# A change to a kernel

A Trainium2 kernel in Tile. Each change is traced through the code before it is run; then its result is given, and at the end why.

## The inputs

From the reference program:

~~~python
D_MODEL = 1024
BATCH = 1
SEQ = 512
DEPTH = 2
N_META = 16
BLOCK = 128
WINDOW = 128
ATT_HEADS = 8
ATT_KV_HEADS = 2
HEAD_DIM = 64
SSM_HEADS = 16
SSM_HEAD_DIM = 64
SSM_INNER = SSM_HEADS * SSM_HEAD_DIM
SSM_GROUPS = 2
SSM_STATE = 64
SSM_CONV = 4
CONF_DIM = D_MODEL
CONF_KERNEL = 31
D_FF = 4 * D_MODEL
EPS = 1e-6
LN_EPS = 1e-5
Q_W = ATT_HEADS * HEAD_DIM
KV_W = ATT_KV_HEADS * HEAD_DIM
BC_W = SSM_GROUPS * SSM_STATE
XBC_W = SSM_INNER + 2 * BC_W
S_Q = Q_W
S_K = S_Q + KV_W
S_V = S_K + KV_W
S_Z = S_V + SSM_INNER
S_XBC = S_Z + XBC_W
IN_W = S_XBC + SSM_HEADS
MIX_W = Q_W + SSM_INNER
N_EVEN = (DEPTH + 1) // 2
N_ODD = DEPTH // 2
FRONT_PAD = BLOCK - N_META
kernel_name = "hybrid_swa_ssd_conformer_trunk"
~~~

The reference program's inputs, by name, type and shape:

~~~text
x: float32 [1, 512, 1024]
meta_tokens: float32 [16, 1024]
mix_norm_even: float32 [1, 1024]
w_in: float32 [1, 1024, 3088]
ssm_conv_w: float32 [1, 4, 1280]
ssm_conv_b: float32 [1, 1280]
dt_bias: float32 [1, 16]
a_log: float32 [1, 16]
d_skip: float32 [1, 16]
ssm_norm_w: float32 [1, 1024]
q_norm: float32 [1, 64]
k_norm: float32 [1, 64]
sinks: float32 [1, 8]
w_out: float32 [1, 1536, 1024]
mix_norm_odd: float32 [1, 1024]
pw1_w: float32 [1, 1024, 2048]
pw1_b: float32 [1, 2048]
dw_w: float32 [1, 31, 1024]
dw_b: float32 [1, 1024]
ln_g: float32 [1, 1024]
ln_b: float32 [1, 1024]
pw2_w: float32 [1, 1024, 1024]
pw2_b: float32 [1, 1024]
mlp_norm: float32 [2, 1024]
w_up: float32 [2, 1024, 4096]
w_down: float32 [2, 4096, 1024]
~~~

## The kernel

This version passes the check below. Parts that the changes do not touch are left out, as marked.

~~~python
from collections import deque
from contextlib import ExitStack
import numpy as np
import concourse.bass as bass
import concourse.tile as tile
from concourse import mybir
from concourse._compat import with_exitstack
F32 = mybir.dt.float32
F32R = mybir.dt.float32r
BF16 = mybir.dt.bfloat16
AF = mybir.ActivationFunctionType
ALU = mybir.AluOpType
# ... lines 13 to 17 left out
T = SEQ + NM
# ... lines 19 to 22 left out
STREAM = ((0, 272), (272, 256))
# ... lines 24 to 37 left out
LATE = 600.0
class Op:
    __slots__ = ("ways", "out", "inp", "lat", "late", "table", "dep")
    def __init__(self, ways, out, inp, lat=0.0, late=0.0, table=0):
        self.ways, self.out, self.inp, self.lat, self.late, self.table, self.dep = ways, out, inp, lat, late, table, 0.0
class Sched:
# ... lines 44 to 51 left out
        self.done = set()
# ... lines 53 to 56 left out
    def part(self, ap):
        t = ap.tensor
        m = self.mem.get(t.name)
        if m is None:
            n = 1
            for x in t.shape[1:]:
                n *= x
            m = self.mem[t.name] = (np.zeros((2, 4, n)), [0.0])
        pat = ap.ap
        n = m[0].shape[2]
        ps = pat[0][0] or n
        p0, f0 = divmod(ap.offset, ps)
        q0, q1 = p0 // 32, (p0 + pat[0][1] + 31) // 32
        a = m[0][:, q0:q1, f0:]
        st = a.strides
        return np.lib.stride_tricks.as_strided(a, a.shape[:2] + tuple(x[1] for x in pat[1:]),
                                               st[:2] + tuple(8 * x[0] for x in pat[1:])), m[1]
# ... lines 74 to 84 left out
    def start(self, op, way):
        e, ns, _, port = way[:4]
# ... lines 87 to 115 left out
    def take(self, pool, shape, dtype, tag, bufs, name):
        slots = self.slots.setdefault((id(pool), tag), [])
        if len(slots) < bufs:
            slots.append([None, 0.0, f"{tag}_{len(slots)}", 0])
            slot = slots[-1]
        else:
            free = [x for x in slots if x[0] is None]
            if not free:
                return None
            slot = min(free, key=lambda x: x[1])
        t = pool.tile(list(shape), dtype, tag=slot[2], bufs=1, name=name)
        slot[0], slot[3] = t.tensor.name, 0
        n = 1
        for x in shape[1:]:
            n *= x
        self.mem[slot[0]] = (np.zeros((2, 4, n)), [slot[1]])
        self.home[slot[0]] = slot
        return t
    def drop(self, *tiles):
        for t in tiles:
            name = t.tensor.name
            slot = self.home.pop(name)
            slot[:2] = None, float(self.mem.pop(name)[0].max()) + SEM
    def spawn(self, gen, prio, name):
        self.threads.append([gen, prio, None, None, 0, name])
    def step(self):
# ... lines 142 to 168 left out
        for th in self.threads:
# ... lines 170 to 178 left out
            key = (t, p, th[4])
# ... lines 180 to 190 left out
def trunk(ctx: ExitStack, tc: tile.TileContext, h0, vecs, cmat, atab, atab0, w_in, w_dt, w_out,
          w_up, w_dn, w_p1, w_p2, out):
    nc = tc.nc
    S = Sched()
    spawn, drop = S.spawn, S.drop
# ... lines 196 to 206 left out
    def TT(o, a, b, op, pool=False):
        n = cols(o)
        ways = [("V", 1.04 * n + 145, lambda: nc.vector.tensor_tensor(o, a, b, op=op), sb(a) and sb(b))]
        if pool:
            ways.append(("G", 2.17 * n + 170, lambda: nc.gpsimd.tensor_tensor(o, a, b, op=op), True))
        return Op(ways, [o], [a, b])
    def STT(o, a, s, b, op0, op1):
        return Op([("V", 1.04 * cols(o) + (145 if isinstance(s, float) else 206),
                    lambda: nc.vector.scalar_tensor_tensor(o, a, s, b, op0=op0, op1=op1), sb(a) and sb(b))],
                  [o], aps(a, s, b))
    def TS(o, a, s1, s2, op0, op1=None):
        kw = {} if op1 is None else {"op1": op1}
        fast = sb(o) and sb(a)
        return Op([("V", 0.52 * cols(o) + 210 if fast else 1.04 * cols(o) + 165,
                    lambda: nc.vector.tensor_scalar(o, a, s1, s2, op0=op0, **kw), fast)], [o], aps(a, s1, s2))
    def VEC(ns, fn, o, *inp, port=False):
        return Op([("V", ns, fn, port)], o if isinstance(o, list) else [o], list(inp))
    def ACT(o, a, f, scale=None, bias=None, accum=None):
        kw = {k: v for k, v in (("scale", scale), ("bias", bias), ("accum_out", accum)) if v is not None}
        ns = 0.836 * cols(o) + 192 + (95 if aps(scale, bias) else 0) + (200 if accum is not None else 0)
        return Op([("A", ns, lambda: nc.scalar.activation(o, a, f, **kw), False)], aps(o, accum), aps(a, scale, bias),
                  table=TABLE.get(f, 0))
    def CP(o, a):
        return Op([("A", 0.836 * cols(o) + 192, lambda: nc.scalar.copy(o, a), False)], [o], [a])
    def VCP(o, a):
        return Op([("V", 1.04 * cols(o) + 150, lambda: nc.vector.tensor_copy(o, a), sb(o) and sb(a))], [o], [a])
# ... lines 233 to 237 left out
    def load(o, a, kb):
        S.part(o)
        return DMA(o, a, kb)
    def MM(ms, late=0.0):
# ... lines 242 to 248 left out
        def go():
# ... lines 250 to 252 left out
    def TR(ts, late=LATE):
        def go():
            for o, a, i in ts:
                nc.tensor.transpose(o, a, i)
        return Op([("P", 100.0 * len(ts), go, False)], [t[0] for t in ts], [t[1] for t in ts], lat=190.0, late=late)
    def BM(*ms):
        return MM(ms, LATE)
    def take(pool, shape, dtype, tag, bufs, name=None):
        name = nm(name or tag)
        return lambda: S.take(pool, shape, dtype, tag, bufs, name)
    const = ctx.enter_context(tc.tile_pool(name="const", bufs=1))
    keep = ctx.enter_context(tc.tile_pool(name="keep", bufs=1))
    tmp = ctx.enter_context(tc.tile_pool(name="tmp", bufs=1))
    ps = ctx.enter_context(tc.tile_pool(name="ps", bufs=1, space=bass.MemoryType.PSUM))
    BANKS = {"mm": 3, "bg": 3, "at": 2}
    def bank(tag, name):
        return take(ps, [128, 512], F32, tag, BANKS[tag], name)
    wide = [0]
    def pmm(name):
        def f():
            t = bank("mm", name)()
            if t is None and sum(x[3] for x in S.slots.get((id(ps), "bg"), ()) if x[0]) < wide[0]:
                t = bank("bg", name)()
                if t is not None:
                    S.home[t.tensor.name][3] = 1
            return t
        return f
    wm = ctx.enter_context(tc.tile_pool(name="wm", bufs=1, side="right"))
    mx = ExitStack()
    mp = mx.enter_context(tc.tile_pool(name="mp", bufs=1, side="right"))
# ... lines 283 to 290 left out
    ident, mle, mgt, ones = cm[:, 0:128], cm[:, 128:256], cm[:, 256:384], cm[:, 384:512]
    heads, pair, mean = cm[:, 512:520], cm[:, 520:522], cm[:, 522:650]
    def V(name, i=0, n=1):
        return vec[:, _V[name] + i:_V[name] + i + n]
    plan = []
# ... lines 296 to 301 left out
    turn = deque(["wm"])
    def expect(srcs, tot, lead=0, cut=0):
        def pieces(src, k, end):
            while k < end:
                pool = turn[0]
                turn.rotate(-1)
                m = min(SIZE[pool], tot - k)
                plan.append((pool, src[:, k:k + m], m))
                k += m
            return k
        ks = [pieces(src, 0, cut) for src in srcs[:lead]]
        for src, k in zip(srcs, ks):
            pieces(src, k, tot)
        for src in srcs[lead:]:
            pieces(src, 0, tot)
# ... lines 317 to 331 left out
    def th_cast():
        i = 0
        while True:
# ... lines 335 to 337 left out
            pool, _, n = plan[i]
# ... lines 339 to 343 left out
    def th_low():
        i = 0
        while True:
# ... lines 347 to 349 left out
            pool, _, n = plan[i]
# ... lines 351 to 362 left out
    def piece():
        i = at_piece[0]
        at_piece[0] += 1
        yield lambda: i in ready
        hi, lo = ready.pop(i)
        return hi, lo, plan[i][2]
    def done_with(hi, lo):
        drop(hi, lo)
        used[0] += 1
    def products(p, pc, k0, ks, tot, x, w0=0, when=None):
        hi, lo, _ = pc
        xh, xl, c0, w = x
        for k in ks:
            if when is not None:
                yield lambda: when(k)
            yield MM([(p[:, :w], hi[:, k - k0], xh[:, k - w0, c0:c0 + w], k == 0, False),
                      (p[:, :w], hi[:, k - k0], xl[:, k - w0, c0:c0 + w], False, False)])
        for k in ks:
            yield MM([(p[:, :w], lo[:, k - k0], xh[:, k - w0, c0:c0 + w], False, k == tot - 1)])
    def dense(name, nts, tot, xs, evac, lead=0, cut=0, when=None):
        nts = list(nts)
        held = []
        for part in range(2 if lead else 0):
# ... lines 386 to 408 left out
        for n in nts[lead:]:
            pcs = []
            for s, x in enumerate(xs):
                p = yield pmm(name)
                k, i = 0, 0
                while k < tot:
                    if s == 0:
                        pcs.append((yield from piece()))
                    pc = pcs[i]
# ... lines 418 to 423 left out
    def small(shape, tag, bufs=1):
        return tmp.tile(shape, F32, tag=tag, bufs=bufs, name=nm(tag))
# ... lines 426 to 432 left out
    rb = [keep.tile([128, 272], F32, name=f"rb{s}") for s in range(2)]
    acc = [keep.tile([128, 272], F32, name=f"acc{s}") for s in range(2)]
    def row_norm(s, a, blocks, eps, key, stay=False):
# ... lines 436 to 454 left out
    done = S.done
    def par(gens, prio, name):
        left = [0]
        def run(g):
            yield from g
            left[0] -= 1
        for g in gens:
            left[0] += 1
            spawn(run(g), prio, name)
        yield lambda: left[0] == 0
    def after(*names):
        return lambda: all(n in done for n in names)
    def sumsq(a, x, first, begun, pool=False, at=None):
# ... lines 468 to 481 left out
    xc = [K(f"kh{s}", F32, f"xc{s}")() for s in range(2)]
# ... lines 483 to 486 left out
    def th_enter(s):
        n = STREAM[s][1]
        def one_(k):
            g = V("g_mix", k)
            hk = hin[s][:, k, :n]
# ... lines 492 to 495 left out
        yield from par([one_(k) for k in range(8)], 2 * s, "enter")
# ... lines 497 to 506 left out
        yield from par([one_(k) for k in range(8)], 1 + 2 * s, "norm")
# ... lines 508 to 554 left out
        yield ACT(e, e, AF.Exp, scale=-1.0)
# ... lines 556 to 580 left out
    oh = mp.tile([128, 4, T], F32R, name="oh")
    ol = mp.tile([128, 4, T], F32R, name="ol")
# ... lines 583 to 625 left out
    def th_silu():
# ... lines 627 to 635 left out
        for s, k in ((0, 0), (0, 4), (1, 0), (1, 4)):
# ... lines 637 to 639 left out
            done.add(f"z{s}{k // 4}")
    vspread = mt.tile([128, 4, 128], F32, name="vspread")
    def th_values(vf):
        for c in range(5):
            t0, bw = blk(c)
            pt = yield bank("at", "vt")
            yield TR([(pt[:bw, :128], vf[:, t0:t0 + bw], ident)])
            yield CP(vtok[:bw, c], pt[:bw, :128])
# ... lines 648 to 650 left out
        p = yield bank("at", "spread")
        e = e[0:16, 0:128]
        yield VCP(e.rearrange("p (h k) -> p h k", h=8), ident[0:16, 0:16].unsqueeze(1).to_broadcast([16, 8, 16]))
        yield BM((p[:, 0:128], e, vtok[0:16, 0], True, True))
        for g in range(2):
            for i in range(4):
                yield ACT(vspread[:, i, 64 * g:64 * g + 64], p[:, 64 * g:64 * g + 64], AF.Copy,
                          scale=heads[:, 4 * g + i:4 * g + i + 1])
        drop(p, e)
        done.add("values")
    qns = mp.tile([128, 1], F32, name="qns")
    nsink = mp.tile([128, 8], F32, name="nsink")
    at = mp.tile([128, 8, 288], BF16, name="at")
    at0 = mp.tile([16, 8, 16], F32, name="at0")
    def th_qk_norm():
        yield after("const")
        p = yield bank("bg", "qk_a")
        for i in range(5):
            yield lambda: (W_K if i == 0 else W_Q + i - 1) in conv4
            sq = yield scq("sqk", i % 2)
            yield ACT(sq, kf if i == 0 else qf[:, i - 1], AF.Square)
            for c in range(5):
                t0, w = blk(c)
                yield BM((p[:w, c * 10 + 2 * i:c * 10 + 2 * i + 2], sq[:, t0:t0 + w], pair, True, True))
            drop(sq)
        v, r, t = (small([128, 5, 10], f"qk{x}") for x in "vrt")
        yield VEC(100, lambda: nc.vector.memset(v[:, 0], 1.0), v[:, 0])
        yield TS(v[0:16, 0], p[0:16, 0:10], 1.0 / HD, 1e-6, ALU.mult, ALU.add)
        yield TS(v[:, 1:], p[:, 10:50].rearrange("p (c h) -> p c h", c=4), 1.0 / HD, 1e-6, ALU.mult, ALU.add)
        drop(p)
        yield from rsqrt(r, t, v)
        for s in range(2):
            c0, n = STREAM[s]
            def spread_back(i):
                q = yield bank("at", "qk_b")
                for c in BLOCKS[s]:
                    t0, w = blk(c)
                    yield BM(*((q[64 * j:64 * j + 64, t0 - c0:t0 - c0 + w], r[0:w, c, 2 * i + j:2 * i + j + 1].to_broadcast([w, 64]),
                                ident[0:w, 0:w], True, True) for j in range(2)))
                d = (kf if i == 0 else qf[:, i - 1])[:, c0:c0 + n]
                yield STT(d, d, V("kn") if i == 0 else qns, q[:, :n], ALU.mult, ALU.mult)
                drop(q)
            yield from par([spread_back(i) for i in range(5)], 2, "qk")
            if s == 0:
                spawn(th_att(), 2, "att")
            done.add(f"qk{s}")
    def o_out(p, g, c):
# ... lines 698 to 700 left out
        yield CP(oh[q0:q0 + 64, :, t0:t0 + w], pv)
        yield TT(ol[q0:q0 + 64, :, t0:t0 + w], pv, oh[q0:q0 + 64, :, t0:t0 + w].bitcast(F32), ALU.subtract)
    def att0():
        pg = []
        for g in range(2):
            pg.append((yield bank("at", "att0")))
        yield BM(*((pg[hh // 4][0:16, hh % 4 * 16:hh % 4 * 16 + 16], qf[64 * (hh // 4):64 * (hh // 4) + 64, hh % 4, 0:16],
# ... lines 708 to 715 left out
        yield VEC(300, lambda: nc.vector.reduce_max(m, s, axis=AX.X), m, s)
        yield STT(m, m, -1.0, nsink[0:16], ALU.mult, ALU.min)
        yield TT(s, s, m.unsqueeze(2).to_broadcast([16, 8, 16]), ALU.add)
        yield ACT(s, s, AF.Exp)
        yield TT(e, m, nsink[0:16], ALU.subtract)
        yield ACT(e, e, AF.Exp)
        yield VEC(300, lambda: nc.vector.reduce_sum(d, s, axis=AX.X), d, s)
        yield TT(d, d, e, ALU.add)
        yield VEC(150, lambda: nc.vector.reciprocal(d, d), d, d)
        yield TT(s, s, d.unsqueeze(2).to_broadcast([16, 8, 16]), ALU.mult)
        p = yield bank("at", "att0")
        yield TR([(p[0:16, hh * 16:hh * 16 + 16], s[:, hh], ident[0:16, 0:16]) for hh in range(8)])
        pt = mt.tile([16, 128], F32, name="a0p")
        yield CP(pt, p[0:16, 0:128])
        drop(p)
        yield after("values")
        for g in range(2):
            p = yield bank("at", "att0")
            yield BM((p[64 * g:64 * g + 64, 0:64], vtok[0:16, 0, 64 * g:64 * g + 64], pt[:, 64 * g:64 * g + 64], True, True))
            yield from o_out(p, g, 0)
            drop(p)
        done.add("att0")
    def att(c):
        t0, w = blk(c)
        nk = 144 if c == 1 else 272
        m0, n0, parts = (128, 0, (c,)) if c == 1 else (0, 16, (c - 1, c))
        n1 = n0 + 128 * len(parts)
        if c == 2:
            kc = kf[:, 0:272]
        else:
            kc = mt.tile([128, 272], F32, tag="kc", bufs=1, name=nm("kc"))
            if c == 1:
                yield CP(kc[:, 0:128], kf[:, t0:t0 + 128])
                yield CP(kc[:, 128:144], kf[:, 0:16])
            else:
                yield CP(kc[:, 0:16], kf[:, 0:16])
                yield CP(kc[:, 16:272], kf[:, t0 - 128:t0 + 128])
        Sx = []
        for g in range(2):
            Sx.append((yield take(mt, [128, 4, 272], F32, f"S{g}", 1, "S")))
        m, e, d = ([mt.tile([128, 4], F32, tag=f"{tg}{g}", bufs=2, name=nm(tg)) for g in range(2)] for tg in ("am", "ae", "ad"))
        tab = lambda hh: at[:, hh, 144:288] if c == 1 else at[:, hh, 0:272]
        def ttr(p, g, i):
            return VEC(1.04 * nk + 230, lambda: nc.vector.tensor_tensor_reduce(
                Sx[g][:, i, :nk], p[:, :nk], tab(4 * g + i), 1.0, -1e30, op0=ALU.add, op1=ALU.max,
                accum_out=m[g][:, i:i + 1]), [Sx[g][:, i, :nk], m[g][:, i:i + 1]], p[:, :nk], tab(4 * g + i))
        for i in range(4):
            p = []
            for g in range(2):
                p.append((yield bank("at", "att_a")))
            yield BM(*((p[g][:, :nk], qf[64 * g:64 * g + 64, i, t0:t0 + 128], kc[64 * g:64 * g + 64, :nk], True, True)
# ... lines 767 to 771 left out
        def softmax(g):
            sk = nsink[:, 4 * g:4 * g + 4]
            yield STT(m[g], m[g], -1.0, sk, ALU.mult, ALU.min)
            yield TT(e[g], m[g], sk, ALU.subtract)
# ... lines 776 to 779 left out
            yield VEC(150, lambda: nc.vector.reciprocal(d[g], d[g]), d[g], d[g])
            def scale(i):
                x = Sx[g][:, i, n0:n1]
                o = TS(x, x, d[g][:, i:i + 1], None, ALU.mult)
                o.ways += ACT(x, x, AF.Copy, scale=d[g][:, i:i + 1]).ways
# ... lines 785 to 787 left out
            yield from par([scale_m()] + [scale(i) for i in range(4)], 2, "att")
        yield from par([softmax(0), softmax(1)], 2, "att")
        p = yield bank("at", "att_b")
        yield TR([(p[:, 0:128], pm.rearrange("p h k -> p (h k)"), ident)])
        pmt = mt.tile([128, 128], F32, tag="pmt", bufs=1, name=nm("pmt"))
        yield CP(pmt, p[:, 0:128])
        drop(p)
        po = yield bank("bg", "att_c")
        for j, vb in enumerate(parts):
            pts = [None, None]
            def turned(g):
                p = yield bank("at", "att_b")
                k0 = n0 + 128 * j
                yield TR([(p[:, i * 128:i * 128 + 128], Sx[g][:, i, k0:k0 + 128], ident) for i in range(4)])
                pts[g] = yield take(mt, [128, 512], F32, f"pt{g}", 1, "pt")
                yield CP(pts[g], p)
                drop(p)
            yield from par([turned(0), turned(1)], 2, "att")
            if j == len(parts) - 1:
                drop(*Sx)
                done.add(f"soft{c}")
            yield BM(*((po[64 * g:64 * g + 64, :], vtok[:, vb, 64 * g:64 * g + 64], pts[g], j == 0, False) for g in range(2)))
            drop(*pts)
        yield BM(*((po[:, i * 128:i * 128 + 128], vspread[:, i], pmt, False, i == 3) for i in range(4)))
        pv = po.rearrange("p (i q) -> p i q", i=4)
        yield CP(oh[:, :, t0:t0 + 128], pv)
        yield TT(ol[:, :, t0:t0 + 128], pv, oh[:, :, t0:t0 + 128].bitcast(F32), ALU.subtract)
        drop(po)
        done.add(f"att{c}")
    def th_att():
        yield after("tables")
        spawn(att0(), 3, "att")
        for c in range(1, 5):
            if c == 3:
                yield after("qk1", "att2", "ssd2")
            spawn(att(c), 2, "att")
            yield after(f"soft{c}")
    state = mp.tile([128, 512], F32, name="state")
    def ssd(c):
        s = 0 if c < 3 else 1
        t0, w = blk(c)
        y0 = t0 - STREAM[s][0]
        yield after("bc")
        cbm = yield take(mt, [128, 2, 128], F32, "cbm", 1, "cbm")
        p = []
        for g in range(2):
            p.append((yield bank("bg", "ssd_a")))
        yield BM(*((p[g][:w, :w], bc[64 * g:64 * g + 64, 0, t0:t0 + w], bc[64 * g:64 * g + 64, 1, t0:t0 + w], True, True)
# ... lines 836 to 839 left out
        if c < 4:
            btok = yield take(mt, [128, 128], F32, "btok", 1, "btok")
            q = yield bank("bg", "ssd_b")
            yield TR([(q[:w, :128], bc[:, 0, t0:t0 + w], ident)])
            yield CP(btok[:w], q[:w, :128])
            drop(q)
        yield after("dt")
# ... lines 847 to 849 left out
        def inputs(g):
            yield after(f"x{g}")
            xdt[g] = yield take(mt, [128, 8, 64], F32, f"xdt{g}", 1, "xdt")
            q = yield bank("bg", "ssd_c")
            yield TR([(q[:w, k * 128:k * 128 + 128], xc[s][:, 4 * g + k, y0:y0 + w], ident) for k in range(4)])
            yield TT(xdt[g][:w], q[:w].rearrange("p (h d) -> p h d", h=8), bcast(dt, g), ALU.mult)
            drop(q)
            if c < 4:
                xw[g] = yield take(mt, [128, 8, 64], F32, f"xw{g}", 1, "xw")
                yield TT(xw[g][:w], xdt[g][:w], bcast(ew, g), ALU.mult, True)
        yield from par([inputs(0), inputs(1)], 2, "ssd")
        po = []
        if c:
            for g in range(2):
                po.append((yield bank("bg", "ssd_f")))
            yield BM(*((po[g][:w], bc[64 * g:64 * g + 64, 1, t0:t0 + w], state[64 * g:64 * g + 64], True, True)
                       for g in range(2)))
        if c < 4:
            q = yield bank("bg", "ssd_g")
            yield BM(*((q[64 * g:64 * g + 64], btok[:w, 64 * g:64 * g + 64], xw[g][:w], True, True) for g in range(2)))
            drop(btok, *xw)
        y = []
        for g in range(2):
            if c:
                y.append((yield take(mt, [128, 8, 64], F32, f"xw{g}", 1, "y")))
# ... lines 875 to 878 left out
                yield VCP(state, q)
            else:
                sv = state.rearrange("p (h d) -> p h d", h=8)
                yield TT(sv, sv, dec[:, c].unsqueeze(2).to_broadcast([128, 8, 64]), ALU.mult, True)
                yield TT(state, state, q, ALU.add)
            drop(q)
        done.add(f"state{c}")
        def outcome(g):
            wt = [None, None]
            def decays(q4):
                h4 = 8 * g + 4 * q4
                wt[q4] = yield take(mt, [128, 4, 128], F32, "wt", 2, "wt")
                R = []
                for j, ad in enumerate((adth, adtl)):
                    R.append((yield take(mt, [128, 4, 128], F32R, f"R{j}", 1, "R")))
                    o = TT(R[j][:w, :, :w], mle[:w, :w].unsqueeze(1).to_broadcast([w, 4, w]),
                           ad.bitcast(F32)[:w, c, h4:h4 + 4].unsqueeze(2).to_broadcast([w, 4, w]), ALU.mult, True)
                    o.ways[1] = (o.ways[1][0], 1.7 * 4 * w + 170, *o.ways[1][2:])
                    yield o
                q = yield bank("bg", "ssd_d")
                pv = q[:w].rearrange("p (h l) -> p h l", h=4)[:, :, :w]
                yield BM(*((pv, mgtr[:w, :w], R[j][:w, :, :w], j == 0, j == 1) for j in range(2)))
                drop(*R)
                yield ACT(pv, pv, AF.Exp)
# ... lines 903 to 926 stand in the diff
        y = xc[s]
        nb = len(BLOCKS[s])
        a = []
        for g in range(2):
            a.append((yield take(tmp, [128, 272], F32, "sqa", 2)))
        begun = [[], []]
        def gated(k):
# ... lines 934 to 940 stand in the diff
                   for g in range(2) for i, c in enumerate(BLOCKS[s])))
        v = small([128, 16], "rs_vsn")[:, :2 * nb]
        yield TS(v, p[:, :2 * nb], 1.0 / 512, 1e-6, ALU.mult, ALU.add)
        drop(p, *a)
        r, t = (small([128, 16], x)[:, :2 * nb] for x in ("rs_rsn", "rs_tsn"))
        yield from rsqrt(r, t, v)
        for g in range(2):
            p = yield bank("bg", "sn_b")
# ... lines 949 to 954 stand in the diff
                yield STT(yk, yk, V("ssmn", k), p[:, :n], ALU.mult, ALU.mult)
                yield CP(sh[s][:, k, :n], yk)
                yield TT(sl[s][:, k, :n], yk, sh[s][:, k, :n].bitcast(F32), ALU.subtract, True)
# ... lines 958 to 963 stand in the diff
            if c == 3:
                yield after("norm0")
            spawn(ssd(c), 2, "ssd")
            yield after(f"state{c}")
    def th_ssd_norm():
        for s in range(2):
            yield after(*(f"ssd{c}" for c in BLOCKS[s]))
            yield from ssd_norm(s)
    def tables():
        yield lambda: len(conv4) > 1
        for hh in range(8):
            raw = yield scr("atr")
            yield load(raw[:, :288], atab[:, hh], 144)
            yield CP(at[:, hh], raw[:, :288])
            drop(raw)
        yield load(at0, atab0, 8)
        done.add("tables")
    def load_h(s, k, n):
        c0, w = STREAM[s]
        yield load(hin[s][:, k:k + n, :w], h0[:, k:k + n, c0:c0 + w], 0.5 * n * w)
        for j in range(k, k + n):
            done.add(f"hin{s}{j}")
    def load_const():
        yield load(vec[:, 8:], vecs[:, 8:], 220)
        yield load(cm, cmat, 325)
        spawn(th_const(), 2, "const")
    def th_const():
        yield ACT(expa, V("alog", 0, 16), AF.Exp)
        yield TS(qns, V("qn"), HD ** -0.5, None, ALU.mult)
        yield TS(nsink, V("sink", 0, 8), -1.0, None, ALU.mult)
        done.add("const")
    def th_dtw():
        raw = yield scr("dtw")
        d = raw[:, :128].rearrange("p (k h) -> p k h", k=8)
        yield load(d, w_dt, 64)
        yield CP(dthl[:, :, 0:16], d)
        yield TT(dthl[:, :, 16:32], d, dthl[:, :, 0:16].bitcast(F32), ALU.subtract)
        drop(raw)
        done.add("dtw")
    def run_th(g, name):
        spawn(g, 2, name)
        yield lambda: True
    def pause(name):
        yield lambda: not any(th[5] == name for th in S.threads)
    def prep(cnt, s, xh_, xl_, g, key, blocks, eps=1e-6):
        def f(k, c0, n, p, other):
            xo = c0 - STREAM[s][0] if key != "fn" else 0
            hk = h[0][:, k, c0:c0 + n]
            gk = V(g, k)
            x, y = xh_[:, k, xo:xo + n], xl_[:, k, xo:xo + n]
            hp = p[:, :n]
            yield other(hp)
            yield ACT(x, hp, AF.Copy, scale=gk)
            yield STT(y, hp, gk, x.bitcast(F32), ALU.mult, ALU.subtract)
            cnt.add(k)
            yield CP(hk, hp)
            yield from sumsq(acc[s][:, xo:xo + n], hp, k == 0, begun, False, p[:, 256:512] if n == 256 else None)
            drop(p)
            cnt.add(("sq", k))
            if len(cnt) == 16:
                spawn(stats(), 0, "stats")
        begun = []
        def stats():
            c0 = blk(blocks[0])[0] - (STREAM[s][0] if key != "fn" else blk(blocks[0])[0])
            yield from row_norm(s, acc[s][:, c0:], blocks, eps, f"{key}{s}")
            done.add(f"{key}{s}")
        return f
    h = [None]
    lt = [None]
    KHr = [None, None]
    KLr = [None, None]
    def next_inputs(s):
        drop(xc[s], sz[s])
        KHr[s] = yield K(f"kh{s}", F32R, f"nh{s}")
        KLr[s] = yield K(f"kl{s}", F32R, f"nl{s}")
# ... lines 1039 to 1098 stand in the diff
        yield from dense(name.replace("up", "dn"), range(8), 8, [(t[7], t[8], 0, t[4]) for t in streams], ev_dn,
                         dlead, dcut, [(lambda k, u=u: k in u) for u in up])
    def add_h(n, c0, w, p):
        hn = h[0][:, n, c0:c0 + w]
        yield TT(hn, p[:, :w], hn, ALU.add)
        drop(p)
    def add_and(post):
        def f(n, c0, w, p):
            yield from post(n, c0, w, p, lambda u: TT(u, u, h[0][:, n, c0:c0 + w], ALU.add))
        return f
# ... lines 1109 to 1118 stand in the diff
                      4: [load_h(1, 0, 2), load_h(1, 2, 2), load_h(1, 4, 2), load_h(1, 6, 2), load_const()],
                      5: [run_th(th_dtw(), "dtw")], 8: [run_th(tables(), "tables")]})
        for s in range(2):
            spawn(th_enter(s), 2 * s, f"enter{s}")
            spawn(th_norm(s), 1 + 2 * s, f"norm{s}")
        spawn(th_dt(), 2, "dt")
        spawn(th_silu(), 2, "silu")
        spawn(th_qk_norm(), 2, "qk")
        spawn(th_ssd(), 2, "ssd")
        spawn(th_ssd_norm(), 1, "ssd_norm")
        X = [(xh[s], xl[s], 0, STREAM[s][1]) for s in range(2)]
        lead = []
        for n in range(2):
            p = yield bank("mm", "in")
            pcs = []
            for k in (0, 4):
                pcs.append((yield from piece()))
                yield from products(p, pcs[-1], k, range(k, k + 4), 8, X[0], 0, lambda k: k in entered[0])
            lead.append((p, pcs))
        for n in range(2):
            p, pcs = lead[n]
            q = yield bank("at", "in")
            for k, pc in zip((0, 4), pcs):
                yield from products(q, pc, k, range(k, k + 4), 8, X[1], 0, lambda k: k in entered[1])
                done_with(*pc[:2])
            spawn(ev_in(n, (p, q)), 1, "inev")
        for n in ORDER[2:]:
            b, pcs = [], []
            for s in range(2):
                p = yield bank("mm", "in")
                b.append(p)
                for i, k in enumerate((0, 4)):
                    if s == 0:
                        pcs.append((yield from piece()))
                    yield from products(p, pcs[i], k, range(k, k + 4), 8, X[s])
                    if s:
                        done_with(*pcs[i][:2])
            spawn(ev_in(n, b), 1, "inev")
        done.add("in")
        yield after("att0", "att2", "qk1")
        for x in ("inev", "qk", "silu", "dt"):
            yield from pause(x)
        m1x.close()
        hp = ctx.enter_context(tc.tile_pool(name="hp", bufs=1))
        h[0] = hp.tile([128, 8, T], F32, name="h")
# ... lines 1164 to 1170 stand in the diff
        yield from mlp(0, 1, [(*A[0], *a0, add_h)], 0, 0, 2, 4)
        yield after("norm1", "att4")
        for x in ("ssd", "att", "ssd_norm"):
            yield from pause(x)
        mtx.close()
        wp = ctx.enter_context(tc.tile_pool(name="wp", bufs=1))
        POOLS["wp"] = (wp, 3, 3, 8)
        turn.clear()
        turn.extend(["wp"] * 3 + ["wm"] * 2)
        expect([w_out[n] for n in range(8)], 12)
        plan_mlp(0, 2, 0, 0, 2)
        plan_mlp(0, 3, 0, 0, 2)
        expect([w_p1[n] for n in range(16)], 8, 4, 6)
        for q in range(NQ):
            plan_mlp(0, q, 0, 0, 2)
        expect([w_p1[n] for n in range(16)], 8, 4, 6)
        expect([w_p2[n] for n in range(8)], 8)
        for q in range(NQ):
            plan_mlp(1, q, 4 if q == 0 else 0, 6, 2)
        expect([w_p2[n] for n in range(8)], 8)
        for q in range(4):
# ... lines 1192 to 1198 stand in the diff
        mx.close()
        lp = ctx.enter_context(tc.tile_pool(name="lp", bufs=1))
        AH = [[lp.tile([128, 8, 272], F32R, name=f"a{'hl'[j]}{s}") for j in range(2)] for s in range(2)]
        U = lp.tile([128, 8, TAPS - 1 + T], F32, name="U")
        Y = lp.tile([128, 8, T], F32, name="Y")
        yield Op([("G", 400, lambda: nc.gpsimd.memset(U[:, :, 0:TAPS - 1], 0.0), True)], [U[:, :, 0:TAPS - 1]], [])
        cc = [cnts.setdefault(f"cn{s}", set()) for s in range(2)]
        prc = [add_and(prep(cc[s], s, KHr[s], KLr[s], "g_odd", "cn", BLOCKS[s])) for s in range(2)]
        hasU = [set(), set()]
        def th_conv(s):
            c0 = NM if s == 0 else STREAM[s][0]
            n = 256
            for k4 in (0, 4):
                p = []
                for i in range(2):
                    p.append((yield bank("at", "conv")))
                for j in range(TAPS):
                    for i in range(4):
                        k = k4 + i
                        yield lambda: k in hasU[s]
                        u = U[:, k, c0 + j:c0 + j + n]
                        o = p[i // 2][:, n * (i % 2):n * (i % 2) + n]
                        if j == 0:
                            yield TS(o, u, V("dww", k * TAPS), V("dwb", k), ALU.mult, ALU.add)
                        else:
                            yield STT(Y[:, k, c0:c0 + n] if j == TAPS - 1 else o, u, V("dww", k * TAPS + j), o,
                                      ALU.mult, ALU.add)
                drop(*p)
                done.add(f"conv{s}{k4}")
        def pw1(s, lead):
            c0, n = STREAM[s]
            sgs = {}
            def ev(i, _, p):
                yield after(f"cn{s}")
                t = p[:, :n]
                yield TT(t, t, rb[s][:, :n], ALU.mult)
                k = i // 2
                if i % 2 == 0:
                    sg = yield take(lp, [128, 272], F32, "sg", 2)
                    yield ACT(sg[:, :n], t, AF.Sigmoid, bias=V("pb1", 8 + k))
                    drop(p)
                    sgs[k] = sg
                else:
                    yield lambda: k in sgs
                    yield STT(U[:, k, TAPS - 1 + c0:TAPS - 1 + c0 + n], t, V("pb1", k), sgs[k][:, :n],
                              ALU.add, ALU.mult)
                    drop(p, sgs[k])
                    hasU[s].add(k)
            yield from dense(f"pw1{s}", range(16), 8, [(KHr[s], KLr[s], 0, n)], ev, lead, 6, [has(f"cn{s}")])
        def th_ln(s, dh, dl, guard):
            c0 = NM if s == 0 else STREAM[s][0]
            n = 256
            blocks = (1, 2) if s == 0 else (3, 4)
            yk = lambda k: Y[:, k, c0:c0 + n]
            p = yield bank("bg", "ln")
            for k in range(8):
                yield after(f"conv{s}{k // 4 * 4}")
                yield BM((p[:, :n], mean, yk(k), k == 0, k == 7))
            halves = []
            def places(p, *at):
                halves[:] = [p[:, i:i + n] for i in at]
            def place():
                return lambda: [halves.pop()] if halves else None
            q = yield bank("bg", "lnq")
            places(q, 0, n)
            halves.append(p[:, n:2 * n])
            a = yield take(lp, [128, 256], F32, "lna", 1)
            begun = []
            def centred(k):
                yield TT(yk(k), yk(k), p[:, :n], ALU.subtract)
                if k:
                    u, = yield place()
                    yield from sumsq(a, yk(k), False, begun, False, u)
                    halves.append(u)
                else:
                    yield from sumsq(a, yk(k), True, begun)
            yield from par([centred(k) for k in range(8)], 1, "ln_")
# ... lines 1276 to 1279 left out
            q = yield bank("bg", "lnq")
            places(q, 0, n)
            halves.append(r[:, n:2 * n])
            def split_(k):
                u, = yield place()
                yield STT(yk(k), yk(k), V("lng", k), r[:, :n], ALU.mult, ALU.mult)
                yield ACT(u, yk(k), AF.Silu, bias=V("lnb", k))
                yield CP(dh[:, k, :n], u)
                yield TT(dl[:, k, :n], u, dh[:, k, :n].bitcast(F32), ALU.subtract)
                halves.append(u)
                cnts.setdefault(f"ln{s}", set()).add(k)
            yield from par([split_(k) for k in range(8)], 1, "ln_")
            drop(r, q)
        def pw2(s, dh, dl, post):
            c0 = NM if s == 0 else STREAM[s][0]
            def ev(n, _, p):
                yield from post(n, c0, 256, p, lambda u: STT(u, u, V("pb2", n), h[0][:, n, c0:c0 + 256], ALU.add, ALU.add))
            yield from dense(f"pw2{s}", range(8), 8, [(dh, dl, 0, 256)], ev, 0, 0, [has(f"ln{s}")])
            done.add(f"pw2{s}")
        yield from mlp(0, 2, [(*A[0], *AH[0], add_h)], 0, 0, 2)
        yield from mlp(0, 3, [(*A[0], *AH[0], prc[0])], 0, 0, 2)
        spawn(th_conv(0), 3, "conv")
        bias[0] = 3000.0
        yield from pw1(0, 4)
        spawn(th_ln(0, KHr[0], KLr[0], lambda: len(hasU[0]) == 8), 1, "ln")
        for q in range(NQ):
            yield from mlp(0, q, [(*A[1], *AH[1], add_h if q < NQ - 1 else prc[1])], 0, 0, 2)
        spawn(th_conv(1), 3, "conv")
        yield from pw1(1, 4)
        yield from pause("ln")
        fc = [cnts.setdefault(f"fn{s}", set()) for s in range(2)]
        prf = [prep(fc[s], s, KHr[1 - s], KLr[1 - s], "g_mlp1", "fn", (1, 2) if s == 0 else (3, 4)) for s in range(2)]
        spawn(th_ln(1, *AH[1], lambda: True), 1, "ln")
        yield from pw2(0, KHr[0], KLr[0], prf[0])
        F = [(s, KHr[1 - s], KLr[1 - s], 0, 256, (NM, STREAM[1][0])[s], f"fn{s}") for s in range(2)]
        def fin(n, c0, w, p):
            o = yield take(lt[0], [128, 272], F32, "ut", 2)
# ... lines 1317 to 1320 left out
        for q in range(4):
            yield from mlp(1, q, [(*F[0], *AH[0], add_h if q < 3 else fin)], 4 if q == 0 else 0, 6, 2)
        yield from pause("ln")
        bias[0] = 0.0
        yield from pw2(1, *AH[1], prf[1])
        for q in range(4):
            yield from mlp(1, q, [(*F[1], *AH[1], add_h if q < 3 else fin)], 4 if q == 0 else 0, 6, 2)
    with tc.manual_schedule():
        nc.sync.dma_start(vec[:, 0:8], vecs[:, 0:8])
        S.part(vec)[0][0][:, :8] = 2500.0
        for g, p, n in ((main(), 5, "main"), (th_load(), 0, "load"), (th_cast(), 1, "cast"),
                        (th_low(), lambda: 0 if split[0] - used[0] < 3 else 4, "low")):
            spawn(g, p, n)
        while S.threads:
            S.step()
def _tiles(w):
    K, N = w.shape
# ... lines 1338 to 1361 left out
def kernel(**inputs):
# ... lines 1363 to 1368 left out
    h0 = np.concatenate([a["meta_tokens"], a["x"][0]], axis=0)
    h0 = h0.T.reshape(8, 128, T).transpose(1, 0, 2)
    col = lambda v: v.reshape(-1, 128).T
    rep = lambda v: np.broadcast_to(v[None], (128, v.shape[0]))
    parts = {
# ... lines 1374 to 1376 left out
        "cb": col(a["ssm_conv_b"][0]), "dskip": col(np.repeat(a["d_skip"][0], HD)), "ssmn": col(a["ssm_norm_w"][0]),
# ... lines 1378 to 1383 left out
    vecs = np.concatenate([parts[n] for n in _V], axis=1)
    w = a["w_in"][0]
    heads = np.concatenate([np.r_[i * HD:i * HD + HD, (i + 4) * HD:(i + 4) * HD + HD] for i in range(4)])
# ... lines 1387 to 1389 left out
    wo = a["w_out"][0]
    w_out = _tiles(np.concatenate([wo[:512][heads], wo[512:]], axis=0))
# ... lines 1392 to 1398 left out
    for name, v in (("h0", h0), ("vecs", vecs), ("cmat", cm), ("atab", tab), ("atab0", tab0), ("w_in", w_in),
                    ("w_dt", w_dt), ("w_out", w_out), ("w_up", w_up), ("w_dn", w_dn), ("w_p1", w_p1), ("w_p2", w_p2)):
        v = np.ascontiguousarray(v)
        arrays[f"in_{name}"] = v
        args.append(nc.dram_tensor(f"in_{name}", v.shape, mybir.dt.from_np(v.dtype), kind="ExternalInput").ap())
# ... lines 1404 to 1408 left out
~~~

## The check

Each version is built for the chip and then run in the instruction-level simulator with its race detector on. The run must end, and the outputs must be finite and agree with the reference within bounds. A version can fail by a data race, a semaphore race, a deadlock, NaN or inf, wrong values, a read of memory that it has not written, or a refusal by the build. The simulator fills memory that was never written with NaN and refuses most reads of bytes that still belong to an earlier tile. Tile gives a tile its slot at its first write; tiles of one tag take their slots in the order in which the code first writes them, while other ready work may be reordered; a deadlock over slots is found when the kernel is built.

## Change 1, to the kernel above

~~~diff
--- before.py
+++ after.py
@@ -903,24 +903,36 @@
                 yield TT(wt[q4][:w, :, :w], pv, cbm[:w, g, :w].unsqueeze(1).to_broadcast([w, 4, w]), ALU.mult)
                 drop(q)
             yield from par([decays(0), decays(1)], 2, "ssd")
+            yield lambda: turned[g]
             q = yield bank("bg", "ssd_e")
-            if c:
-                yf = y[g].rearrange("p h d -> p (h d)")
-                yield BM(*((q[:, k * 128:k * 128 + w], yf[:w, k * 128:k * 128 + 128], ident[:w, :w], k == 0, False)
-                           for k in range(4)))
-                drop(y[g])
             for k in range(4):
                 yield BM(*((q[64 * j:64 * j + 64, k * 128:k * 128 + w], xdt[g][:w, 2 * k + j],
-                            wt[k // 2][:w, 2 * k % 4 + j, :w], c == 0 and k == 0, k == 3) for j in range(2)))
+                            wt[k // 2][:w, 2 * k % 4 + j, :w], True, True) for j in range(2)))
             drop(*wt, xdt[g])
+            if c:
+                x = xc[s][:, 4 * g:4 * g + 4, y0:y0 + w]
+                yield TT(x, x, q.rearrange("p (k l) -> p k l", k=4), ALU.add)
+            else:
+                for k in range(4):
+                    x = xc[s][:, 4 * g + k, y0:y0 + w]
+                    yield STT(x, x, V("dskip", 4 * g + k), q[:, k * 128:k * 128 + w], ALU.mult, ALU.add)
+            drop(q)
+        turned = [not c, not c]
+        def turn(g):
+            q = yield bank("bg", "ssd_h")
+            yf = y[g].rearrange("p h d -> p (h d)")
+            yield TR([(q[:, k * 128:k * 128 + w], yf[:w, k * 128:k * 128 + 128], ident[:w, :w]) for k in range(4)])
+            drop(y[g])
             for k in range(4):
                 x = xc[s][:, 4 * g + k, y0:y0 + w]
                 yield STT(x, x, V("dskip", 4 * g + k), q[:, k * 128:k * 128 + w], ALU.mult, ALU.add)
             drop(q)
-        yield from par([outcome(0), outcome(1)], 2, "ssd")
+            turned[g] = True
+        yield from par([turn(g) for g in range(2) if c] + [outcome(0), outcome(1)], 2, "ssd")
         drop(cbm)
         done.add(f"ssd{c}")
     normed = [set(), set()]
+    rg = [None, None]
     sh, sl = xh, xl
     def ssd_norm(s):
         c0, n = STREAM[s]
@@ -934,7 +946,15 @@
             yk = y[:, k, :n]
             yield after(f"z{s}{k // 4}")
             yield TT(yk, yk, sz[s][:, k, :n], ALU.mult, True)
+            if s == 0:
+                spawn(parts(k), 1, "ssd_norm")
             yield from sumsq(a[k // 4], yk, k % 4 == 0, begun[k // 4], True)
+        def parts(k):
+            yk, gk = y[:, k, :n], V("ssmn", k)
+            yield after("in")
+            yield ACT(sh[s][:, k, :n], yk, AF.Copy, scale=gk)
+            yield STT(sl[s][:, k, :n], yk, gk, sh[s][:, k, :n].bitcast(F32), ALU.mult, ALU.subtract)
+            normed[s].add(k)
         yield from par([gated(k) for k in range(8)], 1, "ssd_norm")
         p = yield bank("bg", "sn_a")
         yield BM(*((p[:, g * nb + i:g * nb + i + 1], a[g][:, blk(c)[0] - c0:blk(c)[0] - c0 + 128], ones[:, 0:1], True, True)
@@ -949,6 +969,12 @@
             yield BM(*((p[:, blk(c)[0] - c0:blk(c)[0] - c0 + blk(c)[1]],
                         r[0:blk(c)[1], g * nb + i:g * nb + i + 1].to_broadcast([blk(c)[1], 128]),
                         ident[0:blk(c)[1], 0:blk(c)[1]], True, True) for i, c in enumerate(BLOCKS[s])))
+            if s == 0:
+                r_ = yield take(tmp, [128, 272], F32, "sqa", 2, "rg")
+                yield CP(r_[:, :n], p[:, :n])
+                rg[g] = r_
+                drop(p)
+                continue
             yield after("in")
             def split_(k):
                 yk = y[:, k, :n]
@@ -958,6 +984,7 @@
                 normed[s].add(k)
             yield from par([split_(k) for k in range(4 * g, 4 * g + 4)], 1, "ssd_norm")
             drop(p)
+        yield lambda: len(normed[s]) == 8
         done.add(f"norm{s}")
     def th_ssd():
         for c in range(5):
@@ -1039,60 +1066,84 @@
     cnts = {}
     def has(key):
         return lambda k: k in cnts.setdefault(key, set())
-    def out_proj(s, pr, nlead):
+    def out_first(s, pr):
+        c0, w = STREAM[s]
+        X = ((oh, ol, c0, w), (sh[s], sl[s], 0, w), (sh[s], sl[s], 0, w))
         post = [None]
+        def ev(g, n, p):
+            hn = h[0][:, n, c0:c0 + w]
+            if g == 0:
+                hk = yield take(lt[0], [128, 272], F32, "ut", 2)
+                yield load(hk[:, :w], h0[:, n, c0:c0 + w], 0.5 * w)
+                yield TT(hn, p[:, :w], hk[:, :w], ALU.add)
+                drop(p, hk)
+                return
+            yield lambda: rg[g - 1] is not None
+            yield TT(p[:, :w], p[:, :w], rg[g - 1][:, :w], ALU.mult)
+            if g == 1:
+                yield from add_h(n, c0, w, p)
+            else:
+                yield from add_and(post[0])(n, c0, w, p)
+        for g in range(3):
+            if g == 2:
+                yield after(f"norm{s}")
+                yield from next_inputs(s)
+                post[0] = pr(s)
+            for n in range(8):
+                p = yield pmm(f"out{s}")
+                pc = yield from piece()
+                yield from products(p, pc, 0, range(4), 4, X[g], -4 * max(g - 1, 0),
+                                    (lambda k, g=g: 4 * (g - 1) + k in normed[s]) if g else None)
+                done_with(*pc[:2])
+                spawn(ev(g, n, p), 1, f"out{s}ev")
+        yield from pause(f"out{s}ev")
+    def out_proj(s, pr):
         c0, w = STREAM[s]
         def ev(n, p):
             hk = yield take(lt[0], [128, 272], F32, "ut", 2)
             yield load(hk[:, :w], h0[:, n, c0:c0 + w], 0.5 * w)
-            yield lambda: n in go
-            yield from post[0](n, c0, w, p, lambda u: TT(u, u, hk[:, :w], ALU.add))
+            yield from post(n, c0, w, p, lambda u: TT(u, u, hk[:, :w], ALU.add))
             drop(hk)
-        go = set()
         X = ((oh, ol, c0, w), (sh[s], sl[s], 0, w))
-        def part(p, pc, k):
-            for a, b, x, w0, when in ((k, min(4, k + pc[2]), X[0], 0, None),
-                                      (max(4, k), k + pc[2], X[1], 4, lambda k: k - 4 in normed[s])):
-                if a < b:
-                    yield from products(p, pc, k, range(a, b), 12, x, w0, when)
-            done_with(*pc[:2])
-        lead = []
-        for n in range(nlead):
-            p = yield pmm(f"out{s}")
-            lead.append(p)
-            spawn(ev(n, p), 1, f"out{s}ev")
-            pc = yield from piece()
-            yield from part(p, pc, 0)
         yield after(f"norm{s}")
         yield from next_inputs(s)
-        post[0] = pr(s)
+        post = pr(s)
         for n in range(8):
-            if n < nlead:
-                p, k = lead[n], 4
-            else:
-                p, k = (yield pmm(f"out{s}")), 0
-                spawn(ev(n, p), 1, f"out{s}ev")
+            p, k = (yield pmm(f"out{s}")), 0
             while k < 12:
                 pc = yield from piece()
-                yield from part(p, pc, k)
+                for a, b, x, w0 in ((k, min(4, k + pc[2]), X[0], 0), (max(4, k), k + pc[2], X[1], 4)):
+                    if a < b:
+                        yield from products(p, pc, k, range(a, b), 12, x, w0)
+                done_with(*pc[:2])
                 k += pc[2]
-            go.add(n)
+            spawn(ev(n, p), 1, f"out{s}ev")
     def mlp(layer, q, streams, lead=0, cut=4, dlead=0, dcut=6):
         name = f"up{layer}{q}" + "".join("AB"[t[0]] for t in streams)
         up = [set() for _ in streams]
         def ev_up(n, i, p):
             s, _, _, xo, w, _, key, ah, al, _ = streams[i]
             j = n - 8 * q
-            yield after(key)
             u = p[:, :w]
-            yield STT(u, u, 0.0, rb[s][:, :w], ALU.max, ALU.mult)
+            if q:
+                yield after(key)
+                yield STT(u, u, 0.0, rb[s][:, :w], ALU.max, ALU.mult)
+            else:
+                yield TS(u, u, 0.0, None, ALU.max)
             yield ACT(u, u, AF.Square)
             yield CP(ah[:, j, :w], u)
             yield TT(al[:, j, :w], u, ah[:, j, :w].bitcast(F32), ALU.subtract)
             drop(p)
             up[i].add(j)
         def ev_dn(n, i, p):
-            s, _, _, _, w, c0, _, _, _, post = streams[i]
+            s, _, _, _, w, c0, key, _, _, post = streams[i]
+            if q == 0:
+                r2 = acc[s][:, :w]
+                yield after(key)
+                if (key, 2) not in done:
+                    done.add((key, 2))
+                    yield TT(r2, rb[s][:, :w], rb[s][:, :w], ALU.mult)
+                yield TT(p[:, :w], p[:, :w], r2, ALU.mult)
             yield from post(n, c0, w, p)
         yield from dense(name, range(8 * q, 8 * q + 8), 8, [t[1:5] for t in streams], ev_up, lead, cut,
                          [has(t[6]) for t in streams])
@@ -1109,10 +1160,18 @@
     def plan_mlp(layer, q, lead=0, cut=4, dlead=0, dcut=6):
         expect([w_up[layer, n] for n in range(8 * q, 8 * q + 8)], 8, lead, cut)
         expect([w_dn[layer, n, :, 8 * q:8 * q + 8] for n in range(8)], 8, dlead, dcut)
+    def warm():
+        z = at.rearrange("p h k -> p (h k)")[:, 0:512]
+        yield VEC(300, lambda: nc.vector.memset(z, 0.0), z)
+        p = yield bank("at", "warm")
+        for _ in range(11):
+            yield Op([("P", 430, lambda: nc.tensor.matmul(p, lhsT=z[:, 0:128], rhs=z, start=True, stop=True), False)], [p], [z])
+        drop(p)
     NQ = 4
     def main():
+        yield from warm()
         expect([w_in[n] for n in ORDER], 8)
-        expect([w_out[n] for n in range(8)], 12, 3, 4)
+        plan.extend(("wm", w_out[n, :, k:k + 4], 4) for k in (0, 4, 8) for n in range(8))
         plan_mlp(0, 0, 2, 4, 2, 4)
         plan_mlp(0, 1, 0, 0, 2, 4)
         extra.update({0: [load_h(0, 0, 1)], 1: [load_h(0, 1, 1), load_h(0, 2, 2)], 2: [load_h(0, 4, 2), load_h(0, 6, 2)],
@@ -1164,7 +1223,8 @@
         lt[0] = ctx.enter_context(tc.tile_pool(name="lt", bufs=1))
         cn = [cnts.setdefault(f"nx{s}", set()) for s in range(2)]
         pr = lambda s: prep(cn[s], s, KHr[s], KLr[s], "g_mlp0", "nx", BLOCKS[s])
-        yield from out_proj(0, pr, 3)
+        yield from out_first(0, pr)
+        drop(*rg)
         A = [(0, KHr[0], KLr[0], 0, STREAM[0][1], STREAM[0][0], "nx0"), None]
         a0 = (xh[0], xl[0])
         yield from mlp(0, 0, [(*A[0], *a0, add_h)], 2, 4, 2, 4)
@@ -1192,7 +1252,7 @@
             plan_mlp(1, q, 4 if q == 0 else 0, 6, 2)
         over.append(True)
         wide[0] = 1
-        yield from out_proj(1, pr, 0)
+        yield from out_proj(1, pr)
         A[1] = (1, KHr[1], KLr[1], 0, STREAM[1][1], STREAM[1][0], "nx1")
         yield from pause("dn01Aev")
         yield from pause("out1ev")
~~~

### Trace

1. The hunks in order.
   - `ssd.outcome`: the transpose of `y[g]` leaves the `ssd_e` group. The SSD matmuls become `True, True`, and `xc[s]` is updated in two parts.
   - New `turn(g)` on a `bg` bank `ssd_h`, with the flags `turned`.
   - `ssd_norm`: for s=0, `parts(k)` writes `sh[0]`, `sl[0]` early. The row factor goes to `rg[g]`, tag `sqa`. A new wait asks for `len(normed[s]) == 8`.
   - `out_first(0)` accumulates three groups into `h[0]`. `out_proj` becomes plain.
   - `mlp` with q=0 applies the squared factor after the down projection, held in `acc[s]`.
   - `warm()` runs 11 matmuls on a zeroed part of `at`. The plan order of `w_out` changes. `drop(*rg)` is added.

2. `ssd_e` flags. Each matmul writes its own 128 columns on partitions 64j to 64j+63, once. Per the Trainium skill's page on PSUM, a starting matmul clears written bits over bank and quadrants, but not data. Nothing accumulates any longer, so k=0's numbers survive k=3's clear. The flags are sound.

3. Shapes. c=0: w=16, and the loop reads `q[:, k * 128:k * 128 + w]`, written bytes only. c=1..4: w=128, so `q.rearrange("p (k l) -> p k l", k=4)` covers 512 written columns and `x` is [128,4,128]. No unwritten column is read.

4. Can the add in `outcome` run before `dskip*x + q` in `turn`? `yield lambda: turned[g]` stands before it, and `turned[g] = True` follows the fourth `STT`. For c=0 the flags start true and `turn` is not spawned, so `y` being empty is harmless. The emission order is fixed, and Tile orders overlapping accesses from it.

5. Does the extra bank close a cycle? `outcome` waits on `turned[g]` holding `wt` and `xdt[g]` but no bank, since `ssd_d` is dropped inside `decays`. `turn` needs one `bg` bank and neither `wt` nor `R`. `att_c` may hold one bank, but its work needs `at` banks. No cycle appears.

6. Names. `def turn` is local to `ssd`, so `expect` still sees the outer deque. `parts` in `ssd_norm` is local too, and distinct from the tuple in `att`.

7. `parts(k)`: it is spawned after the `sz` product is emitted, and reads `yk` beside `sumsq`, which also only reads it. It waits `after("in")`, so the in-projection's reads of `xh[0]` are emitted before the write. `ACT(..., AF.Copy, scale=gk)` with a [128,1] scale and `STT` subtracting the rounded part have the same form as in `prep`. SBUF operands on ScalarE and VectorE are legal.

8. `rg` slots. `drop(p, *a)` frees both `sqa` slots before `rg[0]`, `rg[1]` are taken. `ssd_norm(1)` then wants two `sqa` tiles and stalls until `drop(*rg)`. Does `out_first(0)` depend on stream 1? It waits on `norm0`, `normed[0]`, `rg` and banks, none from `ssd_norm(1)`. Could `sumsq`'s left-out scratch be `sqa`? `gated` already calls it while both slots are held by `a`, so in the passing code that would never progress. Before the drop, `yield from pause(f"out{s}ev")` lets every reader finish. This closes.

9. `norm0`: the new wait needs eight `parts`, which need `in`. Main's `in` does not wait for `norm0`. `ssd(3)` waits for `norm0`; `att(3)` waits only for `qk1`, `att2`, `ssd2`. Main's later wait is for `att0`, `att2`, `qk1`. No loop.

10. Weights and indices. The new plan is k=0,4,8 outermost and n=0..7 inside, 24 pieces of 4. `out_first` takes pieces with g outer, n inner: the same order. Trip g=0: `oh[:, 0..3]`. g=1: w0=0, `sh[:, 0..3]`. g=2: w0=-4, `sh[:, 4..7]`. Start at k=0, stop at k=3. `when` for g=1, k=3 tests 3 in `normed`; for g=2, k=0 it tests 4. Scaling group 1 by `rg[0]` and group 2 by `rg[1]` equals normalising each 512-wide group.

11. Can `ev(1,n)` add into `h` before `ev(0,n)` wrote it? They are eight products apart with three `mm` banks. `ev(0,n)` keeps its bank until its `TT(hn, ...)` is emitted and needs only an `ut` slot and a DMA, while `ev(1,n)` also waits for `rg[0]`. Only a thread starved over eight turns would invert it; there is no explicit flag, so a small risk remains. Between g=1 and g=2 the same spacing holds, with `after(norm0)` and `next_inputs` between. `xc[0]` is dropped there only after `parts` and the sums are emitted.

12. Bank stall: three `ev(1,·)` may hold all `mm` banks until `rg[0]` exists. `ssd_norm` uses `bg` for `sn_a` and `sn_b`, so it proceeds.

13. `out_proj(1)`: 8-wide and 4-wide pieces both run to k=12. The piece crossing 4 is split at `max(4, k)`, and w0=4 gives `sh` index k-4. `norm1` is waited for first.

14. `mlp` q=0 algebra: relu(r·u)² = r²·relu(u)² for positive r, so scaling the down result by `r2` is right. `acc[s]` is free once the key is done, since `row_norm` has read it, and the next `prep` sums into it only at a later phase's last q.

15. `done.add((key, 2))` stands before the yield of the `TT` that writes `r2`. Could another `ev_dn` be emitted in between and read sums of squares? That needs two `ev_dn` live while that `TT` is pending. If several waited on the key together, the reader could even start earlier, since `rb` would be just written. But a down product needs its `up` entries, all eight of them, about 24 matmuls each, after the same inputs that start `stats` at priority 0. The key is thus done long before the first `ev_dn`. Then `TT(r2)` needs VectorE, while the next `ev_dn` comes a matmul group later: for w=272, 12 matmuls at about 0.11 µs is over 1 µs even for a cut half. Ordering rests on timing in the left-out scheduler, but the margin is likely wide. The four keys nx0, nx1, fn0, fn1 are distinct, so each is computed anew.

16. `warm()`: z is 512 BF16 columns of `at` (2304 in all), zeroed by VectorE first. lhsT is [128,128], rhs [128,512], and the output is one F32 bank. Later `CP(at[:, hh], ...)` overwrites z, ordered by Tile. While it runs, `plan` is empty for load and cast. Their guard lines are left out, but the plan is also extended late in main with `over` marking the end, which needs those threads to wait on an empty tail. `expect` and `extra.update` still have no yield between them.

17. Weighing: all operands are legal, `rg` and `turned` are written before use, and no wait cycle was found. The riskiest new access is the `r2` read in `ev_dn`. It is covered by `yield after(key)` together with the spacing of the down products; the accumulation order into `h` is next. Both would fail the check if the scheduler inverted them, which the printed lines make unlikely. The forecast is a pass.

Verdict before the run: it passes the check (chance of passing: 82 in 100).

### Result

The version passed the check.

## Why change 1 passed

A near version was refused by the build:

~~~text
AssertionError: scalar_tensor_tensor: in0 and in1 cannot both be in PSUM; an instruction reads at most one non-scalar input from PSUM (copy one to SBUF first)
  line 1394, in trunk: S.step()
  line 186, in step: self.emit(op, th)
  line 97, in emit: fn()
  line 215, in <lambda>: lambda: nc.vector.scalar_tensor_tensor(o, a, s, b, op0=op0, op1=op1), sb(a) and sb(b))],
~~~

From that version to this one:

~~~diff
--- before.py
+++ after.py
@@ -971,6 +971,7 @@
                         ident[0:blk(c)[1], 0:blk(c)[1]], True, True) for i, c in enumerate(BLOCKS[s])))
             if s == 0:
-                rg[g] = yield take(tmp, [128, 272], F32, "sqa", 2, "rg")
-                yield CP(rg[g][:, :n], p[:, :n])
+                r_ = yield take(tmp, [128, 272], F32, "sqa", 2, "rg")
+                yield CP(r_[:, :n], p[:, :n])
+                rg[g] = r_
                 drop(p)
                 continue
@@ -1128,7 +1129,7 @@
                 yield after(key)
                 yield STT(u, u, 0.0, rb[s][:, :w], ALU.max, ALU.mult)
-                yield ACT(u, u, AF.Square)
             else:
-                yield STT(u, u, 0.0, u, ALU.max, ALU.mult)
+                yield TS(u, u, 0.0, None, ALU.max)
+            yield ACT(u, u, AF.Square)
             yield CP(ah[:, j, :w], u)
             yield TT(al[:, j, :w], u, ah[:, j, :w].bitcast(F32), ALU.subtract)
~~~

The easiest place to break it was the q=0 branch of `ev_up`. Without the row factor, relu squared invites one instruction that reads `u` twice, and `u = p[:, :w]` lies in PSUM.

The near version wrote `STT(u, u, 0.0, u, ALU.max, ALU.mult)`. The build refused it: "in0 and in1 cannot both be in PSUM". The rule is in the message. The Trainium skill's PSUM page agrees, and says the chip would read the second such input as zeros without an error.

This version writes `TS(u, u, 0.0, None, ALU.max)` and then `ACT(u, u, AF.Square)`, each with one PSUM tensor input. The `q` branch multiplies by `rb[s]`, an SBUF tile. The new `TT(p[:, :w], p[:, :w], r2, ALU.mult)` takes `r2` from `acc[s]`, also SBUF.

The lines differ in a second place. The near version stored `rg[g]` before its `CP` was issued, so the wait `rg[g - 1] is not None` could open before the tile had a writer. Now `rg[g] = r_` follows the `CP`. The message does not show this hazard (not run).

The algebra holds because r² times relu(u)² equals relu(r·u)² for positive r. The add in `outcome` is held behind `turned[g]`.

The trace in hindsight. The forecast was right, but the check that separates the two versions is missing. Step 14 treats the algebra of q=0 and when `acc[s]` is free, but not where the inputs lie, and step 17 says "all operands are legal" without testing how many inputs lie in PSUM. It also says `rg` is "written before use" without quoting the order of `CP` and `rg[g] = r_`. Both statements are true here.

Step 2: "writes its own 128 columns" is false for c=0, where w is 16; for c=1 to 4 it is 128.

Steps 4, 8, 9 and 10 close the `turned`, `sqa`, `norm0` and weight-order questions. Steps 11 and 15 rested on spacing in a scheduler that is partly left out. The pass settles them for this build's order only. Step 16 rested on left-out guards, and the run ended without a hang.

To carry over. When a scale is moved out of a fused VectorE operation on a PSUM tile, check that the replacement reads at most one tensor input from PSUM. When a Python name serves as a ready flag, check that it is set after the writing instruction is issued.
